# A change to a kernel

A Trainium2 kernel in raw Bass. Each change is traced through the code before it is run; then its result is given, and at the end why.

## The inputs

From the reference program:

~~~python
D_MODEL = 1024
BATCH = 1
SEQ = 256
DEPTH = 2
CHUNK = 64
Q_BLOCK = 128
EPS = 1e-6
N_EVEN = (DEPTH + 1) // 2
N_ODD = DEPTH // 2
A_HEADS = 8
A_NOPE = 64
A_ROPE = 32
A_V = 64
A_Q_LORA = 256
A_KV_LORA = 128
A_THETA = 10000.0
B_HEADS = 8
B_DH = 64
B_LEFT_CHUNKS = 8
B_BAND = B_LEFT_CHUNKS + 1
B_REL_CLIP = 128
EVEN_IN = A_Q_LORA + A_KV_LORA + A_ROPE + 3 * B_HEADS * B_DH
EVEN_MIX = A_HEADS * A_V + B_HEADS * B_DH
C_HEADS = 8
C_DH = 64
C_ROPE = C_DH // 4
ROPE_THETA = 500000.0
C_MIX = C_HEADS * 2 * C_DH
FF_DENSE = 2752
N_EXPERTS = 8
TOP_K = 2
FF_EXPERT = 3584
kernel_name = 'hybrid_mla_band_diffattn_moe_trunk'
_drawn_inputs = setup_inputs
def setup_inputs(seed: int = 0) -> dict:
    key = jax.random.key(seed)
    ks = iter(jax.random.split(key, 40))
    nrm = lambda shape, scale: jax.random.normal(next(ks), shape, jnp.float32) * scale
    gain = lambda shape: 1.0 + nrm(shape, 0.1)
    d = D_MODEL
    x = nrm((BATCH, SEQ, d), 1.0)
    positions = (jax.random.randint(next(ks), (BATCH, 1), 0, 8192, dtype=jnp.int32)
                 + jnp.arange(SEQ, dtype=jnp.int32)[None, :])
    return {
        'x': x,
        'positions': positions,
        'ev_norm_mix': gain((N_EVEN, d)),
        'ev_w_in': nrm((N_EVEN, d, EVEN_IN), d ** -0.5),
        'ev_g_cq': gain((N_EVEN, A_Q_LORA)),
        'ev_g_ckv': gain((N_EVEN, A_KV_LORA)),
        'ev_w_uq': nrm((N_EVEN, A_Q_LORA, A_HEADS, A_NOPE + A_ROPE), A_Q_LORA ** -0.5),
        'ev_w_ukv': nrm((N_EVEN, A_KV_LORA, A_HEADS, A_NOPE + A_V), A_KV_LORA ** -0.5),
        'ev_a_qnorm': gain((N_EVEN, A_NOPE + A_ROPE)),
        'ev_a_knorm': gain((N_EVEN, A_NOPE + A_ROPE)),
        'ev_b_qnorm': gain((N_EVEN, B_DH)),
        'ev_b_knorm': gain((N_EVEN, B_DH)),
        'ev_b_rel_bias': nrm((N_EVEN, B_HEADS, 2 * B_REL_CLIP + 1), 0.5),
        'ev_w_out': nrm((N_EVEN, EVEN_MIX, d), EVEN_MIX ** -0.5),
        'ev_norm_ff': gain((N_EVEN, d)),
        'ev_ff_gate': nrm((N_EVEN, d, FF_DENSE), d ** -0.5),
        'ev_ff_up': nrm((N_EVEN, d, FF_DENSE), d ** -0.5),
        'ev_ff_down': nrm((N_EVEN, FF_DENSE, d), FF_DENSE ** -0.5),
        'od_norm_mix': gain((N_ODD, d)),
        'od_w_qkv': nrm((N_ODD, d, 3 * C_MIX), d ** -0.5),
        'od_c_qnorm': gain((N_ODD, C_DH)),
        'od_c_knorm': gain((N_ODD, C_DH)),
        'od_lam_q1': nrm((N_ODD, C_DH), 0.1),
        'od_lam_k1': nrm((N_ODD, C_DH), 0.1),
        'od_lam_q2': nrm((N_ODD, C_DH), 0.1),
        'od_lam_k2': nrm((N_ODD, C_DH), 0.1),
        'od_c_subnorm': gain((N_ODD, 2 * C_DH)),
        'od_w_out': nrm((N_ODD, C_MIX, d), C_MIX ** -0.5),
        'od_norm_ff': gain((N_ODD, d)),
        'od_router': nrm((N_ODD, d, N_EXPERTS), d ** -0.5),
        'od_ex_gate': nrm((N_ODD, N_EXPERTS, d, FF_EXPERT), d ** -0.5),
        'od_ex_up': nrm((N_ODD, N_EXPERTS, d, FF_EXPERT), d ** -0.5),
        'od_ex_down': nrm((N_ODD, N_EXPERTS, FF_EXPERT, d), FF_EXPERT ** -0.5),
    }
def setup_inputs(seed=0):
    import zlib
    import numpy as np
    out = dict(_drawn_inputs(seed))
    spreads = {}
    factors = {'od_lam_k1': 8.0, 'od_lam_k2': 6.587}
    for name, (base, spread) in spreads.items():
        noise = np.random.default_rng([zlib.crc32(name.encode()), seed]).standard_normal(out[name].shape)
        drawn = base * np.exp(spread * noise) if base else spread * noise
        out[name] = __import__('jax').numpy.asarray(drawn.astype(out[name].dtype))
    for name, factor in factors.items():
        out[name] = (out[name] * factor).astype(out[name].dtype)
    return out
~~~

## The kernel

This version passes the check below. Parts that the changes do not touch are left out, as marked.

~~~python
import math
from contextlib import ExitStack
import numpy as np
import concourse.bass as bass
from concourse import mybir
F32 = mybir.dt.float32
F32R = mybir.dt.float32r
I32 = mybir.dt.int32
ALU = mybir.AluOpType
ACT = mybir.ActivationFunctionType
AX = mybir.AxisListType
P = 128
D = 1024
T = 256
TT = T // P
DC = D // P
CHUNK = 64
EPS = 1e-6
NEG = -1e30
A_HEADS, A_NOPE, A_ROPE, A_V, A_QL, A_KVL = 8, 64, 32, 64, 256, 128
A_QK = A_NOPE + A_ROPE
B_HEADS, B_DH, B_CLIP = 8, 64, 128
# ... lines 23 to 28 left out
C_HEADS, C_DH, C_ROPE = 8, 64, 16
# ... lines 30 to 32 left out
E = 8
FE = 3584
N = 512
RAW = 7
SPLIT = 3
# ... lines 38 to 45 left out
G_MIX0, G_FF0, G_MIX1, G_FF1 = 0, 8, 16, 24
G_C = 32
G_AQ, G_AK, G_BQ, G_BK, G_CQ, G_CK, G_SUB = 35, 36, 37, 38, 39, 40, 41
G_ROWS = 42
# ... lines 50 to 54 left out
NF = NF_A + NF_C
# ... lines 56 to 82 left out
STREAM = weight_stream()
DENSE = len(STREAM)
EXPERT = expert_stream()
AT = {item: n for n, item in enumerate(STREAM)}
NARROW = 4
WIDE_FROM = AT["gate", 0, 0]
# ... lines 89 to 111 left out
def trunk(nc, w, out):
    with ExitStack() as ctx:
# ... lines 114 to 116 left out
        def sem(name):
            return ctx.enter_context(nc.semaphore(name))
# ... lines 119 to 122 left out
        xT_hi = sb("xT_hi", [P, DC, T], F32R)
        xT_lo = sb("xT_lo", [P, DC, T], F32R)
# ... lines 125 to 132 left out
        eps = sb("eps", [P, 1])
        unread = sb("unread", [P, 1])
        freq = sb("freq", [P, NF])
        gain_rows = sb("gain_rows", [G_ROWS, P])
        gcol = sb("gcol", [P, G_ROWS])
        ga_rot = sb("ga_rot", [P, 2, A_ROPE])
        gc_rot = sb("gc_rot", [P, 2, C_ROPE])
        lamv = sb("lamv", [P, 4, C_DH])
        lams = sb("lams", [P, 8])
        pos_i = sb("pos_i", [P, TT], I32)
        pos_f = sb("pos_f", [P, TT])
        router = sb("router", [P, DC, E])
# ... lines 145 to 186 left out
        bias_rev = carve(tail, 0, B_HEADS, T)
# ... lines 188 to 199 left out
        qtc, ktc = carve(work, 6144, C_HEADS, T), carve(work, 8192, C_HEADS, T)
# ... lines 201 to 205 left out
        sil = carve(work, 8192, 2, N)
        prod = carve(work, 9216, 2, N)
        scaled = carve(work, 12288, 2, N)
        logits_T = carve(work, 0, T)[0:E, :]
        gate_t = carve(work, T, 16, TT, E)
# ... lines 211 to 214 left out
        ps = ctx.enter_context(nc.psum_tensor("ps", [P, 8, N], F32))
# ... lines 216 to 227 left out
        ex_down = w["od_ex_down"][0].rearrange("e (k p) n -> e p k n", p=P)
        landed = [sem(f"landed{r}") for r in range(RAW)]
        hi_ready = sem("hi_ready")
        lo_ready = sem("lo_ready")
# ... lines 232 to 238 stand in the diff
        rel_extended = sem("rel_extended")
        rel_stored = sem("rel_stored")
        bias_landed = sem("bias_landed")
        pool_chain = sem("pool_chain")
        gain_ones = sem("gain_ones")
        consts_ready = sem("consts_ready")
# ... lines 245 to 279 left out
        outputs_ready = sem("outputs_ready")
# ... lines 281 to 283 left out
        yT_ready = sem("yT_ready")
# ... lines 285 to 323 left out
            return x[:, 0:TT * C_HEADS].rearrange("p (t g) -> p t g", t=TT)[:, :, half * C_HEADS // 2:(half + 1) * C_HEADS // 2]
        def score_bank(unit):
            return SCORE_BANKS[unit % len(SCORE_BANKS)]
        def output_bank(layer, n):
# ... lines 328 to 334 stand in the diff
            return j * N, min(N, total - j * N)
        def blocks(bank, n=4):
            return ps[:, bank, 0:n * P].rearrange("p (a b) -> p a b", b=P)
        def gains(first, n, width):
            return gcol[:, first:first + n].unsqueeze(2).to_broadcast([P, n, width])
        def cT(x, t):
            return x[:, 0:3, t * P:(t + 1) * P]
# ... lines 342 to 348 stand in the diff
                    src, total = {"in": (w_in, EVEN_IN), "gate": (ff_gate, FF), "up": (ff_up, FF),
                                  "qkv": (w_qkv, 3 * C_MIX)}[kind]
                    a, m = cols(j, total)
# ... lines 352 to 356 left out
                if kind in ("out0", "out1"):
                    return [(w_out0 if kind == "out0" else w_out1)[:, 2 * u:2 * u + 2, :]]
                k = 4 * j + 2 * u
                if len(pieces(n)) == 2:
# ... lines 361 to 366 stand in the diff
                    sp.wait_ge(pv_done, A_HEADS + B_HEADS)
                for (r, a, m), src in zip(pieces(n), rows(n)):
                    k = src.shape[1]
                    dst = raw[0:r, raw_of(n), a:a + m].rearrange("p (k n) -> p k n", k=k)
                    sp.dma_start(dst, src).then_inc(landed[raw_of(n)], 16)
            def load_expert(i, e):
                for q, (kind, j, u) in enumerate(EXPERT):
                    sp.wait_ge(lo_ready, i * len(EXPERT) + DENSE + q - RAW + 1)
                    one = bass.ds(e, 1)
                    if kind == "down":
                        src = ex_down[one, :, 4 * j + 2 * u:4 * j + 2 * u + 2, :]
                    else:
                        src = (ex_gate if kind == "gate" else ex_up)[one, :, 4 * u:4 * u + 4, j * N:(j + 1) * N]
                    r = raw_of(DENSE + q)
                    dst = raw[:, r, :].rearrange("p (k n) -> p k n", k=2 if kind == "down" else 4)
                    sp.dma_start(dst, src.rearrange("e p k n -> p (e k) n")).then_inc(landed[r], 16)
            load_expert(0, 0)
            with sp.Fori(1, E) as i:
                load_expert(i, i)
            sp.wait_ge(routed, 1)
            n_over = sp.value_load(over_i[0:1, SPARE:SPARE + 1], min_val=0, max_val=SPARE)
            for s in range(SPARE):
                with sp.If(n_over > s):
                    e = sp.value_load(over_i[0:1, s:s + 1], min_val=0, max_val=E - 1)
                    load_expert(E + s, e)
            sp.wait_ge(scatter_read, 4 * (n_over + E))
            sp.dma_start(out[0].rearrange("(t p) d -> p t d", p=P), h[:, :, :]).then_inc(stored, 16)
            sp.wait_ge(stored, 16)
# ... lines 395 to 400 stand in the diff
            pool.wait_ge(pool_chain, 3)
            pool.affine_select(out=ident[:, :], in_=ident[:, :], compare_op=ALU.not_equal, fill=1.0,
                               base=0, pattern=[[-1, P]], channel_multiplier=1).then_inc(consts_ready, 1)
            pool.affine_select(out=tri[:, :], in_=tri[:, :], compare_op=ALU.is_gt, fill=0.0,
                               base=0, pattern=[[1, P]], channel_multiplier=-1).then_inc(consts_ready, 1)
# ... lines 406 to 412 stand in the diff
        n_consts = 6 + NF + 1
        @block.scalar
        def _(act):
            chain = [0]
            def link(ins):
# ... lines 418 to 446 stand in the diff
                    act.wait_ge(landed[raw_of(n)], 16 * landings(n))
                    if n >= SPLIT:
                        act.wait_ge(unit_used, n - SPLIT + 1)
                    for r, a, m in pieces(n):
                        ins = act.activation(w_hi[0:r, n % SPLIT, a:a + m], raw[0:r, raw_of(n), a:a + m], ACT.Copy)
                    ins.then_inc(hi_ready, 1)
                done[0] = max(done[0], end)
            def parts(c, dst, n=N):
                act.wait_ge(scaled_ready, c + 1)
                act.activation(dst, scaled[:, c % 2, 0:n].rearrange("p (a b) -> p a b", b=P), ACT.Copy).then_inc(parts_hi, 1)
            def norm_parts(k, c):
                for f in range(4):
                    t, half = divmod(f, 2)
                    parts(c + f, xT_hi[:, 4 * half:4 * half + 4, t * P:(t + 1) * P])
            def load_root_table():
                act.activation(unread[:, :], eps[:, :], ACT.Sqrt)
            def norm_roots(k):
                if k:
# ... lines 465 to 472 stand in the diff
                        act.wait_ge(xT_psum, 4 * k)
                    link(act.activation(xs[:, t, :], h[:, t, :], ACT.Square, accum_out=ssq[:, 2 * k + t:2 * k + t + 1]))
                    act.activation(root[:, 2 * k + t:2 * k + t + 1], ssq[:, 2 * k + t:2 * k + t + 1], ACT.Sqrt,
                                   scale=1.0 / D, bias=eps[:, 0:1]).then_inc(root_ready, 1)
            def project(kind, layer, u, total, chunks):
                for j in chunks:
                    a, m = cols(j, total)
                    n = AT[kind, j, 1]
                    split_to(n + SPLIT + 1 if kind != "in" else min(n + SPLIT + 1, AT["out0", 0, 0]))
                    act.wait_ge(unit_used, n + 1)
                    act.activation(u[:, 0, a:a + m], ps[:, 4 + 2 * (j % 2), 0:m], ACT.Copy).then_inc(proj_act[layer], 1)
            def turn_q(f, dst, rows, col):
                act.wait_ge(qk_psum, f + 1)
                act.activation(dst, blocks(f % 4)[0:rows], ACT.Copy, scale=gcol[0:rows, col:col + 1]).then_inc(q_turned, 1)
# ... lines 487 to 492 left out
            def turn_p(head, pt):
                act.wait_ge(p_psum, head + 1)
                if head >= 2:
                    act.wait_ge(pv_done, head - 1)
                act.activation(pt[:, head % 2, :], ps[:, 2 + head % 2, 0:384], ACT.Copy).then_inc(p_turned, 1)
            def turn_y(layer, half):
                for t in range(TT):
                    f = 2 * half + t
                    act.wait_ge(yT_psum, 4 * layer + f + 1)
                    scale = 1.0 if layer == 0 else gcol[:, G_SUB:G_SUB + 1]
                    act.activation(xT_hi[:, 4 * half:4 * half + 4, t * P:(t + 1) * P], blocks(f), ACT.Copy,
                                   scale=scale).then_inc(yT_hi, 1)
            norm_roots(0)
# ... lines 506 to 511 stand in the diff
            project("in", 0, u0, EVEN_IN, [0])
            act.wait_ge(proj_vec[0], 1)
            act.wait_ge(proj_act[0], 1)
            act.activation(sq_c, u0[:, :, 0:O_BQ], ACT.Square).then_inc(u_squared, 1)
            act.wait_ge(u_sums, 1)
            act.activation(rs[:, 0:2], ss[:, 0:2], ACT.Sqrt, scale=1.0 / A_QL, bias=eps[:, 0:1])
            act.activation(rs[:, 2:4], ss[:, 2:4], ACT.Sqrt, scale=1.0 / A_KVL, bias=eps[:, 0:1])
            act.activation(rs[:, 4:6], ss[:, 4:6], ACT.Sqrt, scale=1.0 / A_ROPE, bias=eps[:, 0:1]).then_inc(u_roots, 1)
# ... lines 520 to 522 left out
            act.wait_ge(unit_used, AT["uq", 0, 0] + 1)
            for t in range(TT):
                for m, (a, n) in enumerate(((0, 512), (512, 256))):
                    act.activation(qa[:, t, a:a + n], ps[:, 2 * t + m, 0:n], ACT.Copy).then_inc(up_act, 1)
            split_to(AT["ukv", 0, 0] + SPLIT + 1)
            act.wait_ge(up_act, 4)
            act.wait_ge(up_vec, 4)
            act.activation(sqa, qa.rearrange("p t (g d) -> p (t g) d", d=A_QK), ACT.Square)
            act.activation(sqk, kva.rearrange("p t (g d) -> p t g d", d=A_NOPE + A_V)[:, :, :, 0:A_NOPE],
                           ACT.Square).then_inc(a_squared, 1)
            split_to(AT["in", UP_AFTER, 0] + SPLIT + 1)
            act.wait_ge(a_sums, 1)
            act.activation(rs[:, 0:32], ss[:, 0:32], ACT.Sqrt, scale=1.0 / A_NOPE, bias=eps[:, 0:1])
            act.activation(rs[:, 32:48], ss[:, 32:48], ACT.Sqrt, scale=1.0 / A_ROPE, bias=eps[:, 0:1]).then_inc(a_roots, 1)
# ... lines 537 to 541 left out
            act.activation(rs[:, 48:80], ss[:, 48:80], ACT.Sqrt, scale=1.0 / B_DH, bias=eps[:, 0:1]).then_inc(u_roots, 1)
            project("in", 0, u0, EVEN_IN, range(UP_AFTER + 1, IN_J))
            for t in range(TT):
                for half in range(2):
                    turn_q(4 * t + 2 * half, qta[0:A_QK, 4 * half:4 * half + 4, t * P:(t + 1) * P], A_QK, G_AQ)
            for t in range(TT):
                turn_q(8 + 2 * t, qtb[:, :, t * P:(t + 1) * P], P, G_BQ)
            act.wait_ge(lam_sums, 1)
# ... lines 550 to 556 stand in the diff
                if i >= TURN_LAG:
                    turn_p(i - TURN_LAG, pt0)
            turn_y(0, 0)
            turn_y(0, 1)
            split_to(WIDE_FROM + SPLIT - 1)
            norm_roots(1)
            norm_parts(1, 6)
            split_to(WIDE_FROM + SPLIT)
            for j in range(FCH + 1):
                for t in range(TT):
                    if j < FCH:
                        split_to(AT["gate", j, t] + SPLIT + 1)
# ... lines 569 to 575 left out
                if j < FCH:
                    m = cols(j, FF)[1]
                    act.wait_ge(unit_used, AT["gate", j, 1] + 1)
# ... lines 579 to 582 left out
                    split_to(AT["up", j, 1] + SPLIT + 1)
            last_down = AT["qkv", 0, 0] - 1
            split_to(last_down + SPLIT)
            norm_roots(2)
            split_to(last_down + SPLIT + 1)
            norm_parts(2, 10)
            for m in range(2):
# ... lines 590 to 595 left out
                act.activation(part_groups(rs, m), part_groups(ss, m), ACT.Sqrt, scale=1.0 / C_DH, bias=eps[:, 0:1]).then_inc(u_roots, 1)
# ... lines 597 to 600 left out
            def square_outputs(half):
                act.wait_ge(outputs_ready, 4 + 2 * half + 2)
                act.activation(sqo[:, :, half * N:(half + 1) * N], xs[:, :, half * N:(half + 1) * N], ACT.Square).then_inc(o_squared, 1)
            def output_roots(half):
                act.wait_ge(o_sums, half + 1)
                act.activation(half_heads(rs, half), half_heads(ss, half), ACT.Sqrt, scale=1.0 / (2 * C_DH), bias=eps[:, 0:1]).then_inc(o_roots, 1)
# ... lines 607 to 620 left out
            def split_unit(i, q):
                r = raw_of(DENSE + q)
                act.wait_ge(landed[r], i * (16 * len(EXPERT) // RAW) + 16 * (DENSE_LANDINGS[r] + q // RAW + 1))
                act.wait_ge(unit_used, i * len(EXPERT) + DENSE + q - SPLIT + 1)
# ... lines 625 to 630 left out
            def outputs(i):
                act.wait_ge(unit_used, i * len(EXPERT) + DENSE)
                act.activation(ysb[:, 0:N], ps[:, 6, :], ACT.Copy).then_inc(y_act, 1)
            def expert(i, first_item=False):
                first = i * len(EXPERT) + DENSE
# ... lines 636 to 639 left out
                for q, (kind, j, u) in enumerate(EXPERT):
                    if q + SPLIT < len(EXPERT):
                        split_unit(i, q + SPLIT)
                    if kind == "gate" and u == 1:
                        if j >= 2:
                            act.wait_ge(prod_done, i * ECH + j - 1)
                        act.wait_ge(unit_used, first + q + 1)
# ... lines 647 to 673 left out
        def _(dve):
# ... lines 675 to 680 left out
            def split_to(end):
                for n in range(done[0], min(end, DENSE)):
                    dve.wait_ge(hi_ready, n + 1)
                    for r, a, m in pieces(n):
                        ins = dve.tensor_tensor(w_lo[0:r, n % SPLIT, a:a + m], raw[0:r, raw_of(n), a:a + m],
                                                w_hi[0:r, n % SPLIT, a:a + m].bitcast(F32), ALU.subtract)
                    ins.then_inc(lo_ready, 1)
                done[0] = max(done[0], end)
            def scale(c, bank, n, first):
                dve.tensor_tensor(scaled[:, c % 2, 0:n * P].rearrange("p (a b) -> p a b", b=P), blocks(bank, n),
                                  gains(first, n, P), ALU.mult).then_inc(scaled_ready, 1)
# ... lines 692 to 696 left out
            def norm_apply(k, first, c):
                for t in range(TT):
                    col = slice(2 * k + t, 2 * k + t + 1)
                    dve.wait_ge(root_ready, 2 * k + t + 1)
                    link(dve.reciprocal(rstd[:, col], root[:, col]))
                    dve.tensor_scalar(xs[:, t, :], h[:, t, :], rstd[:, col], None, ALU.mult).then_inc(xs_ready, 1)
                if k == 0:
                    turn_gains()
                for f in range(5):
                    if f < 4:
                        dve.wait_ge(xT_psum, 4 * k + f + 1)
                        if f >= 2:
                            dve.wait_ge(xT_ready, 4 * k + f - 1)
                        scale(c + f, f, 4, first + 4 * (f % 2))
                    if f >= 1:
                        t, half = divmod(f - 1, 2)
                        v = (slice(None), slice(4 * half, 4 * half + 4), slice(t * P, (t + 1) * P))
                        low_part(c + f - 1, xT_lo[v], xT_hi[v]).then_inc(xT_ready, 1)
# ... lines 715 to 720 left out
            def project(kind, layer, u, total, chunks):
                for j in chunks:
# ... lines 723 to 725 left out
                    dve.wait_ge(unit_used, n + 1)
                    dve.tensor_copy(u[:, 1, a:a + m], ps[:, 5 + 2 * (j % 2), 0:m]).then_inc(proj_vec[layer], 1)
# ... lines 728 to 734 left out
            def turn_k(f, dst, rows, col):
                dve.wait_ge(qk_psum, f + 1)
                dve.tensor_scalar(dst, blocks(f % 4)[0:rows], gcol[0:rows, col:col + 1], None, ALU.mult).then_inc(k_turned, 1)
# ... lines 738 to 748 left out
            def low_y(layer, half):
                for t in range(TT):
                    f = 2 * half + t
                    v = (slice(None), slice(4 * half, 4 * half + 4), slice(t * P, (t + 1) * P))
                    dve.wait_ge(yT_hi, 4 * layer + f + 1)
                    if layer == 0:
                        ins = dve.tensor_tensor(xT_lo[v], blocks(f), xT_hi[v].bitcast(F32), ALU.subtract)
                    else:
                        ins = dve.scalar_tensor_tensor(out=xT_lo[v], in0=blocks(f), scalar=gcol[:, G_SUB:G_SUB + 1],
                                                       in1=xT_hi[v].bitcast(F32), op0=ALU.mult, op1=ALU.subtract)
                    ins.then_inc(yT_ready, 1)
            def add_out(banks, last):
                dve.wait_ge(unit_used, last + 1)
                for n in range(4):
                    t, nn = divmod(n, 2)
                    dve.tensor_tensor(h[:, t, nn * N:(nn + 1) * N], h[:, t, nn * N:(nn + 1) * N],
                                      ps[:, banks[n], :], ALU.add).then_inc(h_ready, 1)
# ... lines 766 to 772 stand in the diff
            for t in range(TT):
                ins = dve.tensor_scalar(angle[:, t, :], freq[:, :], pos_f[:, t:t + 1], None, ALU.mult)
            link(ins)
            dve.tensor_scalar(turns[:, 0, :, :], angle[:, :, :], 1.0 / (2 * math.pi), None, ALU.mult)
# ... lines 777 to 781 left out
                                               in1=angle[:, :, :], op0=ALU.mult, op1=ALU.add)
            link(ins)
            for part in (TURN_2, TURN_3):
                link(dve.scalar_tensor_tensor(out=trig[:, :, :, :], in0=turns[:, :, :, :], scalar=-part,
# ... lines 786 to 803 stand in the diff
            for head in range(B_HEADS):
                dve.tensor_tensor(bias[:, head, :], reversed_keys(head, 0, T), mask[:, P:384], ALU.add)
            project("in", 0, u0, EVEN_IN, [0])
            dve.wait_ge(u_squared, 1)
# ... lines 808 to 815 left out
            for t in range(TT):
                dve.scalar_tensor_tensor(out=kr[:, t, :], in0=u0[:, t, O_KR:O_BQ], scalar=rs[:, 4 + t:5 + t],
                                         in1=ga_rot[:, 1, :], op0=ALU.mult, op1=ALU.mult)
            for t in range(TT):
                dve.wait_ge(c_psum, t + 1)
                scale(4 + t, t, 3, G_C)
# ... lines 822 to 824 left out
            dve.wait_ge(unit_used, AT["ukv", 0, 0] + 1)
            for t in range(TT):
                for m in range(2):
                    dve.tensor_copy(kva[:, t, m * N:(m + 1) * N], ps[:, 4 + 2 * t + m, :]).then_inc(up_vec, 1)
            split_to(AT["ukv", 0, 0] + SPLIT + 1)
            dve.wait_ge(a_squared, 1)
            dve.tensor_reduce(ss[:, 0:16], sqa[:, :, 0:A_NOPE], AX.X, ALU.add)
            dve.tensor_reduce(ss[:, 16:32].rearrange("p (t g) -> p t g", t=TT), sqk, AX.X, ALU.add)
            dve.tensor_reduce(ss[:, 32:48], sqa[:, :, A_NOPE:A_QK], AX.X, ALU.add).then_inc(a_sums, 1)
            split_to(AT["in", UP_AFTER, 0] + SPLIT + 1)
# ... lines 835 to 850 left out
            def turn_mla_keys(t):
                for half in range(2):
                    turn_k(4 * t + 2 * half + 1, kta[0:A_QK, 4 * half:4 * half + 4, t * P:(t + 1) * P], A_QK, G_AK)
            def tables(first, n, groups):
                return [trig[:, m, :, first:first + n].unsqueeze(2).to_broadcast([P, TT, groups, n]) for m in (1, 0)]
            cos, sin = tables(0, NF_A, A_HEADS)
            rotate(q4[:, :, :, A_NOPE:A_NOPE + NF_A], q4[:, :, :, A_NOPE + NF_A:A_QK], cos, sin, rot_a)
            rotate(kr[:, :, 0:NF_A], kr[:, :, NF_A:A_ROPE], trig[:, 1, :, 0:NF_A], trig[:, 0, :, 0:NF_A], rot_k)
            dve.tensor_copy(kh[:, :, :, A_NOPE:A_QK], kr.unsqueeze(2).to_broadcast([P, TT, A_HEADS, A_ROPE])).then_inc(qk_normed, 1)
            dve.wait_ge(u_squared, 2)
            dve.tensor_reduce(ss[:, 48:80].rearrange("p (t g) -> p t g", t=TT),
                              sq_b.rearrange("p t (g d) -> p t g d", d=B_DH), AX.X, ALU.add).then_inc(u_sums, 1)
# ... lines 863 to 865 left out
            for t in range(TT):
                heads = u0[:, t, O_BQ:O_BV].rearrange("p (g d) -> p g d", d=B_DH)
                ins = dve.tensor_tensor(heads, heads, rs[:, 48 + 16 * t:64 + 16 * t].unsqueeze(2).to_broadcast([P, 16, B_DH]), ALU.mult)
# ... lines 869 to 871 left out
            for t in range(TT):
                turn_k(8 + 2 * t + 1, ktb[:, :, t * P:(t + 1) * P], P, G_BK)
            def head_outputs(layer, g):
                per, width, step = (2, 2 * C_DH, 2) if layer else (4, A_V, 1)
                first = g * per
                dve.wait_ge(pv_done, 16 * layer + first + per)
                if not layer:
                    link(dve.reciprocal(rinv[:, first:first + per, :], psum_l[:, first:first + per, :]))
                n = per * width
                r = rinv[:, first * step:(first + per) * step, :].rearrange("p (k s) t -> p s t k", s=step)[:, 0]
                bank = output_bank(layer, first)[0]
                dve.tensor_tensor(xs[:, :, g * n:(g + 1) * n].rearrange("p t (k d) -> p t k d", d=width),
                                  ps[:, bank, 0:TT * n].rearrange("p (t k d) -> p t k d", t=TT, d=width),
# ... lines 885 to 892 stand in the diff
                    row = bias[:, u - A_HEADS, :]
                    added, factor = [(0, P, row[:, P:T]), (P, T, row)], B_DH ** -0.5
                scores(u, u, s0, u % S0, factor, added, u - S0 if u >= S0 else None)
                if u in (10, 14):
                    head_outputs(0, (u - 10) // 4)
            for g in (2, 3):
# ... lines 899 to 905 stand in the diff
            for j in range(FCH + 1):
                for t in range(TT):
                    if j < FCH:
                        split_to(AT["gate", j, t] + SPLIT + 1)
                    if j >= 1:
# ... lines 911 to 913 left out
                        if m % P:
                            v = (slice(0, m % P), whole, slice(t * P, (t + 1) * P))
                            dve.tensor_tensor(hT_lo[v], ps[0:m % P, 3, whole * P:(whole + 1) * P], hT_hi[v].bitcast(F32), ALU.subtract)
                        v = (slice(None), slice(0, whole), slice(t * P, (t + 1) * P))
                        dve.tensor_tensor(hT_lo[v], blocks(3, whole), hT_hi[v].bitcast(F32), ALU.subtract).then_inc(ff_hT, 1)
                if j < FCH:
                    m = cols(j, FF)[1]
                    split_to(AT["up", j, 0] + SPLIT + 1)
                    dve.wait_ge(unit_used, AT["up", j, 1] + 1)
# ... lines 923 to 925 left out
                    split_to(AT["up", j, 1] + SPLIT + 1)
            last_down = AT["qkv", 0, 0] - 1
            split_to(last_down + SPLIT)
            add_out([4, 5, 6, 7], last_down)
            norm_apply(2, G_MIX1, 10)
            split_to(last_down + SPLIT + 1)
# ... lines 932 to 977 left out
            def output_norm(half):
# ... lines 979 to 985 left out
                dve.tensor_tensor(heads, heads, r.unsqueeze(3).to_broadcast([P, TT, C_HEADS // 2, 2 * C_DH]), ALU.mult).then_inc(y_ready, 1)
# ... lines 987 to 1010 left out
            dve.tensor_copy(logits_T[:, :], ps[0:E, 4, 0:T]).then_inc(logits_copied, 1)
# ... lines 1012 to 1071 left out
            def gathered(i):
                for half in range(2):
                    dve.wait_ge(gather_psum, 2 * i + half + 1)
                    dve.tensor_tensor(scaled[:, half, :].rearrange("p (a b) -> p a b", b=P), blocks(2 + half),
                                      gains(G_FF1 + 4 * half, 4, P), ALU.mult).then_inc(scaled_ready, 1)
# ... lines 1077 to 1081 left out
            def outputs(i):
                dve.wait_ge(unit_used, i * len(EXPERT) + DENSE)
                dve.tensor_copy(ysb[:, N:D], ps[:, 7, :]).then_inc(y_vec, 1)
            def add_scattered(i, n):
                t, nn = divmod(n, 2)
# ... lines 1087 to 1089 left out
            def expert(i, first_item=False):
                first = i * len(EXPERT) + DENSE
# ... lines 1092 to 1095 left out
                for q, (kind, j, u) in enumerate(EXPERT):
# ... lines 1097 to 1111 left out
                    if kind == "up" and u == 1:
                        dve.wait_ge(silu_done, i * ECH + j + 1)
                        dve.wait_ge(unit_used, first + q + 1)
# ... lines 1115 to 1132 left out
        def _(pe):
            def split(n):
                pe.wait_ge(lo_ready, n + 1)
                k = {"uq": 2, "ukv": 1, "out0": 2, "out1": 2, "down": 2}.get(STREAM[n][0], 4)
                m = pieces(n)[0][2] if len(pieces(n)) == 1 else 2 * D
                return [x[:, n % SPLIT, 0:m].rearrange("p (k n) -> p k n", k=k) for x in (w_hi, w_lo)]
            def product(out, x_hi, x_lo, hi, lo, start, stop):
                pe.matmul(out, x_hi, hi, start=start, stop=False)
                pe.matmul(out, x_hi, lo, start=False, stop=False)
                return pe.matmul(out, x_lo, hi, start=False, stop=stop)
# ... lines 1143 to 1149 left out
            def project(layer, kind, total, k, chunks):
                for j in chunks:
                    m = cols(j, total)[1]
                    for u in range(2):
                        hi, lo = split(AT[kind, j, u])
                        for t in range(TT):
# ... lines 1156 to 1159 left out
                            elif u == 0 and j >= 2:
                                pe.wait_ge((proj_act if t == 0 else proj_vec)[layer], j - 1)
                            tok = slice(t * P, (t + 1) * P)
# ... lines 1163 to 1166 left out
                        ins.then_inc(unit_used, 1)
# ... lines 1168 to 1181 left out
            def scores(unit, q, k):
# ... lines 1183 to 1186 left out
                pe.matmul(ps[:, b, P:384], q(1), k(T), start=True, stop=True).then_inc(scores_psum, 1)
            def turn_p(head, ready, count, s, slot):
                pe.wait_ge(ready, count)
                if head >= 2:
                    pe.wait_ge(p_turned, head - 1)
                for n in range(3):
                    ins = pe.transpose(ps[:, 2 + head % 2, n * P:(n + 1) * P], s[:, slot, n * P:(n + 1) * P], ident[:, :])
                ins.then_inc(p_psum, 1)
            def weigh_values(layer, n, pt, v, width):
                head = 16 * layer + n
                bank, at = output_bank(layer, n)
                per = 2 if layer else 4
                pe.wait_ge(p_turned, head + 1)
                if n % per == 0 and n >= 2 * per:
                    pe.wait_ge(outputs_ready, 4 * layer + n // per - 1)
                p = pt[:, head % 2, :]
                out0, out1 = (ps[:, bank, a:a + width] for a in at)
                pe.matmul(out0, p[:, 0:P], v(0), start=True, stop=True)
# ... lines 1205 to 1211 stand in the diff
                        pe.wait_ge(outputs_ready, 2 * half + 2)
                    for t in range(TT):
                        for n in range(4):
# ... lines 1215 to 1233 stand in the diff
            norm_turn(0)
            project(0, "in", EVEN_IN, 0, range(UP_AFTER))
            pe.wait_ge(c_ready, TT)
            hi, lo = split(AT["uq", 0, 0])
            for t in range(TT):
                for m, (a, n) in enumerate(((0, 512), (512, 256))):
                    for c in range(2):
                        ins = product(ps[:, 2 * t + m, 0:n], cT(hT_hi, t)[:, c, :], cT(hT_lo, t)[:, c, :],
                                      hi[:, c, a:a + n], lo[:, c, a:a + n], c == 0, c == 1)
            ins.then_inc(unit_used, 1)
            hi, lo = split(AT["ukv", 0, 0])
            for t in range(TT):
                pe.wait_ge(proj_act[0], t + 1)
                pe.wait_ge(proj_vec[0], t + 1)
                for m in range(2):
                    ins = product(ps[:, 4 + 2 * t + m, :], cT(hT_hi, t)[:, 2, :], cT(hT_lo, t)[:, 2, :],
                                  hi[:, 0, m * N:(m + 1) * N], lo[:, 0, m * N:(m + 1) * N], True, True)
            ins.then_inc(unit_used, 1)
            project(0, "in", EVEN_IN, 0, range(UP_AFTER, IN_J))
            pe.wait_ge(qk_normed, 1)
            for t in range(TT):
                for half in range(2):
                    for m, src in enumerate((qa, ka)):
                        turn_heads(4 * t + 2 * half + m,
                                   lambda n: src[:, t, (4 * half + n) * A_QK:(4 * half + n + 1) * A_QK], A_QK)
            pe.wait_ge(qk_normed, 2)
            for t in range(TT):
                for m, first in enumerate((O_BQ, O_BK)):
                    turn_heads(8 + 2 * t + m, lambda n: u0[:, t, first + n * P:first + (n + 1) * P], P)
# ... lines 1263 to 1284 left out
            for j in range(FCH + 1):
                for part, kind in enumerate(("gate", "up")):
                    for u in range(2):
                        if j < FCH:
                            m = cols(j, FF)[1]
                            hi, lo = split(AT[kind, j, u])
                            for t in range(TT):
# ... lines 1292 to 1297 left out
                                tok = slice(t * P, (t + 1) * P)
# ... lines 1299 to 1302 left out
                            ins.then_inc(unit_used, 1)
# ... lines 1304 to 1312 left out
                if j >= 1:
                    pe.wait_ge(ff_hT, TT * j)
                    for k in range(4 * (j - 1), min(4 * j, FK)):
                        if k % 2 == 0:
                            hi, lo = split(AT["down", j - 1, k % 4 // 2])
                        r = min(P, FF - k * P)
                        for n in range(4):
                            t, nn = divmod(n, 2)
                            tok, col = slice(t * P, (t + 1) * P), slice(nn * N, (nn + 1) * N)
                            ins = product(ps[:, 4 + n, :], hT_hi[0:r, k % 4, tok], hT_lo[0:r, k % 4, tok],
                                          hi[0:r, k % 2, col], lo[0:r, k % 2, col], k == 0, k == FK - 1)
                        if k % 2 == 1:
                            ins.then_inc(unit_used, 1)
# ... lines 1326 to 1372 left out
            def scatter(i):
# ... lines 1374 to 1376 left out
                for n in range(4):
                    t, nn = divmod(n, 2)
                    pe.matmul(ps[:, 2 + n, :], wselT[:, t, :], ysb[:, nn * N:(nn + 1) * N], start=True, stop=True).then_inc(scatter_psum, 1)
            def expert(i, first_item=False):
                first = i * len(EXPERT) + DENSE
                def turn(j):
                    pe.wait_ge(prod_done, i * ECH + j + 1)
                    if j >= 2:
                        pe.wait_ge(hT_ready, i * ECH + j - 1)
                    elif not first_item:
                        pe.wait_ge(scatter_read, 4 * (i - 1) + 2 + j + 1)
                    if j == ECH - 1:
                        pe.wait_ge(wselT_ready, i + 1)
                    for n in range(4):
                        ins = pe.transpose(ps[:, 4 + j % 2, n * P:(n + 1) * P], prod[:, j % 2, n * P:(n + 1) * P], ident[:, :])
                    ins.then_inc(turn_done, 1)
                pe.wait_ge(xg_ready, 2 * i + 2)
                for q, (kind, j, u) in enumerate(EXPERT):
# ... lines 1395 to 1398 left out
                    pe.wait_ge(lo_ready, first + q + 1)
                    k = (DENSE + q) % SPLIT
                    hi, lo = w_hi[:, k, :], w_lo[:, k, :]
                    if kind == "down":
                        for c in range(2):
                            for nn in range(2):
                                col = slice(c * D + nn * N, c * D + (nn + 1) * N)
                                ins = product(ps[:, 6 + nn, :], hT_hi[:, 2 * u + c, 0:P], hT_lo[:, 2 * u + c, 0:P], hi[:, col], lo[:, col],
                                              j == 0 and u == 0 and c == 0, j == ECH - 1 and u == 1 and c == 1)
                    else:
# ... lines 1409 to 1413 left out
                        for c in range(4):
                            col = slice(c * N, (c + 1) * N)
                            ins = product(ps[:, bank, :], xT_hi[:, 4 * u + c, 0:P], xT_lo[:, 4 * u + c, 0:P], hi[:, col], lo[:, col],
                                          u == 0 and c == 0, u == 1 and c == 3)
                    ins.then_inc(unit_used, 1)
# ... lines 1419 to 1440 left out
        def _(pool):
# ... lines 1442 to 1444 left out
            for head in range(B_HEADS):
                shifted = bass.AP(rel_scratch.tensor, head * 384 + 1, [[1, P], [1, T]])
                pool.dma_start(bias_rev[:, head, :], shifted).then_inc(bias_landed, 16)
# ... lines 1448 to 1468 left out
~~~

## The check

Each version is built for the chip and then run in the instruction-level simulator with its race detector on. The run must end, and the outputs must be finite and agree with the reference within bounds. A version can fail by a data race, a semaphore race, a deadlock, NaN or inf, wrong values, a read of memory that it has not written, or a refusal by the build. The simulator fills memory that was never written with NaN and refuses most reads of bytes that still belong to an earlier tile. The race detector takes semaphore waits and drains, with what follows from them, as order. Queue order serves between TensorE's matmuls and transposes, except in the row-tile case below; on another engine it does not order a compute instruction's write after an earlier compute instruction's read, whatever the distance. It also counts as data races, when nothing orders them, two engines on one PSUM bank and 32-partition quadrant, reads included; two matmuls from different row tiles of one tiling mode into one bank and quadrant; and two Pool instructions in which different Q7 cores both read or both write the same 16 partitions, the cores being counted from each operand's start partition. A wait on an engine's compute instruction covers its earlier compute instructions. Most reads of SBUF or PSUM bytes last written under another tensor's name are refused, padding included.

## Change 1, to the kernel above

~~~diff
--- before.py
+++ after.py
@@ -232,7 +232,8 @@
         unit_used = sem("unit_used")
         scaled_ready = sem("scaled_ready")
         parts_hi = sem("parts_hi")
-        x_landed = sem("x_landed")
+        x_landed = [sem("x_landed0"), sem("x_landed1")]
+        pos_landed = sem("pos_landed")
         gains_landed = sem("gains_landed")
         rows_landed = sem("rows_landed")
         rel_landed = sem("rel_landed")
@@ -328,7 +329,7 @@
             per, width = (2, 2 * C_DH) if layer else (4, A_V)
             return 4 + n // per % 2, [t * per * width + n % per * width for t in range(TT)]
         n_gains = 17
-        n_rows = 10
+        n_rows = 9
         IN_J = -(-EVEN_IN // N)
         QKV_J = 3 * C_MIX // N
         def cols(j, total):
@@ -342,7 +343,23 @@
         block = ctx.enter_context(nc.Block())
         @block.sync
         def _(sp):
-            sp.dma_start(h[:, :, :], w["x"][0].rearrange("(t p) d -> p t d", p=P)).then_inc(x_landed, 16)
+            for t in range(TT):
+                sp.dma_start(h[:, t, :], w["x"][0, t * P:(t + 1) * P, :]).then_inc(x_landed[t], 16)
+            sp.wait_ge(gain_ones, 1)
+            for first, name in ((G_MIX0, "ev_norm_mix"), (G_FF0, "ev_norm_ff"), (G_MIX1, "od_norm_mix"), (G_FF1, "od_norm_ff")):
+                sp.dma_start(gain_rows[first:first + DC, :], w[name][0].rearrange("(k p) -> k p", p=P)).then_inc(gains_landed, 16)
+            sp.dma_start(gain_rows[G_C:G_C + 2, :], w["ev_g_cq"][0].rearrange("(k p) -> k p", p=P)).then_inc(gains_landed, 16)
+            sp.dma_start(gain_rows[G_C + 2:G_C + 3, :], w["ev_g_ckv"]).then_inc(gains_landed, 16)
+            sp.dma_start(gain_rows[G_SUB:G_SUB + 1, :], w["od_c_subnorm"]).then_inc(gains_landed, 16)
+            def head_gains():
+                for row, name in ((G_AQ, "ev_a_qnorm"), (G_AK, "ev_a_knorm")):
+                    sp.dma_start(gain_rows[row:row + 1, 0:A_NOPE], w[name][:, 0:A_NOPE]).then_inc(gains_landed, 16)
+                for row, name in ((G_BQ, "ev_b_qnorm"), (G_BK, "ev_b_knorm")):
+                    for m in range(2):
+                        sp.dma_start(gain_rows[row:row + 1, m * B_DH:(m + 1) * B_DH], w[name]).then_inc(gains_landed, 16)
+                for row, name in ((G_CQ, "od_c_qnorm"), (G_CK, "od_c_knorm")):
+                    for m in range(2):
+                        sp.dma_start(gain_rows[row:row + 1, m * C_DH + C_ROPE:(m + 1) * C_DH], w[name][:, C_ROPE:C_DH]).then_inc(gains_landed, 16)
             def rows(n):
                 kind, j, u = STREAM[n]
                 if kind in ("in", "gate", "up", "qkv"):
@@ -361,6 +378,8 @@
                     return [ff_down[k * P:(k + 1) * P, :].unsqueeze(1), ff_down[(k + 1) * P:FF, :].unsqueeze(1)]
                 return [ff_down[k * P:(k + 2) * P, :].rearrange("(k p) n -> p k n", p=P)]
             for n in range(DENSE):
+                if n == 1:
+                    head_gains()
                 if before(n) is not None:
                     sp.wait_ge(lo_ready, before(n) + 1)
                 elif raw_of(n) >= NARROW:
@@ -395,6 +414,7 @@
         @block.gpsimd
         def _(pool):
             pool.memset(gain_rows[:, :], 1.0).then_inc(gain_ones, 1)
+            pool.memset(eps[:, :], EPS).then_inc(consts_ready, 1)
             pool.memset(ident[:, :], 0.0).then_inc(pool_chain, 1)
             pool.memset(tri[:, :], 1.0).then_inc(pool_chain, 1)
             pool.memset(mask[:, :], 0.0).then_inc(pool_chain, 1)
@@ -406,7 +426,6 @@
             pool.memset(mask[0:CHUNK, CHUNK:P], NEG).then_inc(consts_ready, 1)
             pool.memset(mask[0:CHUNK, 384 - CHUNK:384], NEG).then_inc(consts_ready, 1)
             pool.memset(ones[:, :], 1.0).then_inc(consts_ready, 1)
-            pool.memset(eps[:, :], EPS).then_inc(consts_ready, 1)
             for f in range(NF):
                 pool.memset(freq[:, f:f + 1], float(FREQ[f])).then_inc(consts_ready, 1)
             pool.iota(slots_i[:, :], pattern=[[1, P]], base=0, channel_multiplier=0).then_inc(consts_ready, 1)
@@ -418,29 +437,16 @@
                 chain[0] += 1
                 ins.then_inc(act_chain, 1)
                 act.wait_ge(act_chain, chain[0])
-            act.wait_ge(gain_ones, 1)
-            for first, name in ((G_MIX0, "ev_norm_mix"), (G_FF0, "ev_norm_ff"), (G_MIX1, "od_norm_mix"), (G_FF1, "od_norm_ff")):
-                act.dma_start(gain_rows[first:first + DC, :], w[name][0].rearrange("(k p) -> k p", p=P)).then_inc(gains_landed, 16)
-            act.dma_start(gain_rows[G_C:G_C + 2, :], w["ev_g_cq"][0].rearrange("(k p) -> k p", p=P)).then_inc(gains_landed, 16)
-            act.dma_start(gain_rows[G_C + 2:G_C + 3, :], w["ev_g_ckv"]).then_inc(gains_landed, 16)
-            act.dma_start(gain_rows[G_SUB:G_SUB + 1, :], w["od_c_subnorm"]).then_inc(gains_landed, 16)
-            for row, name in ((G_AQ, "ev_a_qnorm"), (G_AK, "ev_a_knorm")):
-                act.dma_start(gain_rows[row:row + 1, 0:A_NOPE], w[name][:, 0:A_NOPE]).then_inc(gains_landed, 16)
-            for row, name in ((G_BQ, "ev_b_qnorm"), (G_BK, "ev_b_knorm")):
-                for m in range(2):
-                    act.dma_start(gain_rows[row:row + 1, m * B_DH:(m + 1) * B_DH], w[name]).then_inc(gains_landed, 16)
-            for row, name in ((G_CQ, "od_c_qnorm"), (G_CK, "od_c_knorm")):
-                for m in range(2):
-                    act.dma_start(gain_rows[row:row + 1, m * C_DH + C_ROPE:(m + 1) * C_DH], w[name][:, C_ROPE:C_DH]).then_inc(gains_landed, 16)
-            act.dma_start(pos_i[:, :], w["positions"][0].rearrange("(t p) -> p t", p=P)).then_inc(rows_landed, 16)
+            act.dma_start(pos_i[:, :], w["positions"][0].rearrange("(t p) -> p t", p=P)).then_inc(pos_landed, 16)
             act.dma_start(rel[:, 0:2 * B_CLIP + 1], w["ev_b_rel_bias"][0]).then_inc(rel_landed, 16)
-            for m, name in enumerate(("ev_a_qnorm", "ev_a_knorm")):
-                act.dma_start(ga_rot[:, m, :], w[name][0, A_NOPE:A_QK].partition_broadcast(P)).then_inc(rows_landed, 16)
-            for m, name in enumerate(("od_c_qnorm", "od_c_knorm")):
-                act.dma_start(gc_rot[:, m, :], w[name][0, 0:C_ROPE].partition_broadcast(P)).then_inc(rows_landed, 16)
-            for m, name in enumerate(("od_lam_q1", "od_lam_k1", "od_lam_q2", "od_lam_k2")):
-                act.dma_start(lamv[:, m, :], w[name][0].partition_broadcast(P)).then_inc(rows_landed, 16)
-            act.dma_start(router[:, :, :], w["od_router"][0].rearrange("(k p) e -> p k e", p=P)).then_inc(rows_landed, 16)
+            def load_rows():
+                for m, name in enumerate(("ev_a_qnorm", "ev_a_knorm")):
+                    act.dma_start(ga_rot[:, m, :], w[name][0, A_NOPE:A_QK].partition_broadcast(P)).then_inc(rows_landed, 16)
+                for m, name in enumerate(("od_c_qnorm", "od_c_knorm")):
+                    act.dma_start(gc_rot[:, m, :], w[name][0, 0:C_ROPE].partition_broadcast(P)).then_inc(rows_landed, 16)
+                for m, name in enumerate(("od_lam_q1", "od_lam_k1", "od_lam_q2", "od_lam_k2")):
+                    act.dma_start(lamv[:, m, :], w[name][0].partition_broadcast(P)).then_inc(rows_landed, 16)
+                act.dma_start(router[:, :, :], w["od_router"][0].rearrange("(k p) e -> p k e", p=P)).then_inc(rows_landed, 16)
             done = [0]
             def split_to(end):
                 for n in range(done[0], min(end, DENSE)):
@@ -465,8 +471,8 @@
                     load_root_table()
                 for t in range(TT):
                     if k == 0:
-                        act.wait_ge(x_landed, 16)
-                        act.wait_ge(consts_ready, n_consts)
+                        act.wait_ge(x_landed[t], 16)
+                        act.wait_ge(consts_ready, 1)
                     else:
                         act.wait_ge(h_ready, 4 * (k - 1) + 2 * (t + 1))
                     if k:
@@ -506,6 +512,8 @@
             split_to(1)
             norm_parts(0, 0)
             split_to(SPLIT)
+            load_rows()
+            act.wait_ge(rows_landed, 16 * n_rows)
             act.activation(router_hi[:, :, :], router[:, :, :], ACT.Copy).then_inc(router_split, 1)
             act.wait_ge(angles_ready, 1)
             act.activation(trig[:, :, :, :], turns[:, :, :, :], ACT.Sin).then_inc(trig_ready, 1)
@@ -550,7 +558,7 @@
             act.activation(lams[:, 2:4], lams[:, 0:2], ACT.Exp).then_inc(lam_exps, 1)
             out0 = AT["out0", 0, 0]
             for i in range(A_HEADS + B_HEADS + TURN_LAG):
-                if i in (3, 6, 9):
+                if i in (4, 7, 10):
                     split_to(out0 + i // 3)
                 if i < A_HEADS + B_HEADS:
                     exponentials(i, i, s0, i % S0)
@@ -766,7 +774,7 @@
             dve.wait_ge(rel_landed, 16)
             dve.tensor_copy(rel[:, 2 * B_CLIP + 1:384],
                             rel[:, 2 * B_CLIP:2 * B_CLIP + 1].to_broadcast([B_HEADS, 383 - 2 * B_CLIP])).then_inc(rel_extended, 1)
-            dve.wait_ge(rows_landed, 16 * n_rows)
+            dve.wait_ge(pos_landed, 16)
             dve.wait_ge(consts_ready, n_consts)
             dve.tensor_copy(slots_f[:, :], slots_i[:, :])
             link(dve.tensor_copy(pos_f[:, :], pos_i[:, :]))
@@ -786,18 +794,18 @@
                                               in1=trig[:, :, :, :], op0=ALU.mult, op1=ALU.add))
             link(dve.tensor_scalar(trig[:, 1, :, :], trig[:, 1, :, :], math.pi / 2, None, ALU.add))
             dve.tensor_scalar(turns[:, :, :, :], trig[:, :, :, :], PI_BELOW, -PI_BELOW, ALU.min, ALU.max).then_inc(angles_ready, 1)
+            norm_apply(0, G_MIX0, 0)
+            st = bias_rev.ap[0][0]
+            def reversed_keys(head, first, n):
+                last = bias_rev[:, head, T - 1 - first:T - first]
+                return bass.AP(last.tensor, last.offset, [[st, P], [-1, n]])
+            split_to(SPLIT)
             for m in range(2):
                 ins = dve.tensor_tensor(lamv[:, 2 * m, :], lamv[:, 2 * m, :], lamv[:, 2 * m + 1, :], ALU.mult)
             link(ins)
             for m in range(2):
                 ins = dve.tensor_reduce(lams[:, m:m + 1], lamv[:, 2 * m, :], AX.X, ALU.add)
             ins.then_inc(lam_sums, 1)
-            norm_apply(0, G_MIX0, 0)
-            st = bias_rev.ap[0][0]
-            def reversed_keys(head, first, n):
-                last = bias_rev[:, head, T - 1 - first:T - first]
-                return bass.AP(last.tensor, last.offset, [[st, P], [-1, n]])
-            split_to(SPLIT)
             dve.wait_ge(router_split, 1)
             dve.tensor_tensor(router_lo[:, :, :], router[:, :, :], router_hi[:, :, :].bitcast(F32), ALU.subtract).then_inc(router_split, 1)
             dve.wait_ge(bias_landed, 16 * B_HEADS)
@@ -885,8 +893,8 @@
                                   r.unsqueeze(3).to_broadcast([P, TT, per, width]), ALU.mult).then_inc(outputs_ready, 1)
             out0 = AT["out0", 0, 0]
             for u in range(A_HEADS + B_HEADS):
-                if u in (3, 6, 9):
-                    split_to(out0 + u // 3)
+                if u in (6, 9, 12):
+                    split_to(out0 + u // 3 - 1)
                 if u < A_HEADS:
                     added, factor = [(0, 384, mask[:, :])], A_QK ** -0.5
                 else:
@@ -899,7 +907,7 @@
                 head_outputs(0, g)
             low_y(0, 0)
             low_y(0, 1)
-            split_to(WIDE_FROM + SPLIT - 1)
+            split_to(WIDE_FROM + 2)
             add_out([4, 5, 6, 7], AT["out0", 0, DC // 2 - 1])
             norm_apply(1, G_FF0, 6)
             split_to(WIDE_FROM + SPLIT)
@@ -1205,7 +1213,7 @@
                 pe.matmul(out1, p[:, P:2 * P], v(0), start=True, stop=False)
                 pe.matmul(out1, p[:, 2 * P:384], v(1), start=False, stop=True).then_inc(pv_done, 1)
             def out_projection(layer):
-                for half in range(2):
+                def turn(half):
                     if layer:
                         pe.wait_ge(y_ready, half + 1)
                     else:
@@ -1215,19 +1223,21 @@
                             c = 4 * half + n
                             ins = pe.transpose(ps[:, 2 * half + t, n * P:(n + 1) * P], xs[:, t, c * P:(c + 1) * P], ident[:, :])
                         ins.then_inc(yT_psum, 1)
-                    if half == 0:
-                        pe.wait_ge(outputs_ready, 4 * layer + 4)
-                    pe.wait_ge(yT_ready, 4 * layer + 2 * half + 2)
-                    for u in (2 * half, 2 * half + 1):
-                        hi, lo = split(AT[f"out{layer}", 0, u])
-                        for c in range(2):
-                            k = 2 * u + c
-                            for n in range(4):
-                                t, nn = divmod(n, 2)
-                                tok, col = slice(t * P, (t + 1) * P), slice(nn * N, (nn + 1) * N)
-                                ins = product(ps[:, 4 + n, :], xT_hi[:, k, tok], xT_lo[:, k, tok], hi[:, c, col], lo[:, c, col],
-                                              k == 0, k == DC - 1)
-                        ins.then_inc(unit_used, 1)
+                turn(0)
+                pe.wait_ge(outputs_ready, 4 * layer + 4)
+                for u in range(DC // 2):
+                    if u == 1:
+                        turn(1)
+                    pe.wait_ge(yT_ready, 4 * layer + 2 * (u // 2) + 2)
+                    hi, lo = split(AT[f"out{layer}", 0, u])
+                    for c in range(2):
+                        k = 2 * u + c
+                        for n in range(4):
+                            t, nn = divmod(n, 2)
+                            tok, col = slice(t * P, (t + 1) * P), slice(nn * N, (nn + 1) * N)
+                            ins = product(ps[:, 4 + n, :], xT_hi[:, k, tok], xT_lo[:, k, tok], hi[:, c, col], lo[:, c, col],
+                                          k == 0, k == DC - 1)
+                    ins.then_inc(unit_used, 1)
             pe.wait_ge(consts_ready, n_consts)
             pe.wait_ge(gains_landed, 16 * n_gains)
             pe.transpose(ps[:, 7, 0:G_ROWS], gain_rows[:, :], ident[0:G_ROWS, 0:G_ROWS]).then_inc(gains_turned, 1)
~~~

### Trace

1. The hunks in order, no judgement yet.
 - Semaphores: `x_landed` becomes a list of two, and `pos_landed` is new.
 - `n_rows` goes from 10 to 9.
 - SP: x is loaded as two DMAs into `h[:, t, :]`. The gain DMAs move here behind `gain_ones`, and `head_gains()` is issued at n == 1.
 - Pool: the `eps` memset moves up and is now the first `consts_ready` increment.
 - ACT: the gain DMAs are removed. The position DMA increments `pos_landed`. The DMAs for `ga_rot`, `gc_rot`, `lamv` and `router` go into `load_rows()`.
 - ACT `norm_roots(0)` waits on `x_landed[t]` and on `consts_ready` 1.
 - ACT calls `load_rows()` and waits on `rows_landed` after `split_to(SPLIT)`.
 - ACT attention loop: the splits are at i = 4, 7, 10.
 - DVE: the early wait is now `pos_landed`. The `lamv` arithmetic moves behind `norm_apply(0)` and `split_to(SPLIT)`.
 - DVE attention loop: the splits are at u = 6, 9, 12. One `split_to` end is rewritten as `WIDE_FROM + 2`.
 - PE: `out_projection` issues the second half's transposes (banks 2 and 3) after unit 0.

2. x landing. `h[:, 0, :]` takes tokens 0 to 127 and `h[:, 1, :]` takes tokens 128 to 255, the same layout as the former rearrange. ACT waits on `x_landed[t]` before the Square of half t. DVE reads `h[:, t, :]` after `root_ready` 2k+t+1, and that increment comes after ACT's wait for half t. Each list semaphore counts a single DMA, so 16 has one meaning. Closed by `act.wait_ge(x_landed[t], 16)`.

3. Gains. The first group is 4 + 1 + 1 + 1 = 7 DMAs. `head_gains` is 2 + 4 + 4 = 10. The total of 17 equals `n_gains`. Could a DMA write run against Pool's memset of `gain_rows`? `sp.wait_ge(gain_ones, 1)` stands before all of them. Could SP block before `head_gains`? It is called at n == 1, right after unit 0's load. PE reads `gain_rows` only after 16 * 17 = 272. No cycle shows, since Pool's memset waits on nothing.

4. `consts_ready` at 1. Could another increment meet ACT's wait in place of `eps`? The next increments are the affine_selects, behind `pool.wait_ge(pool_chain, 3)`. Those `pool_chain` memsets follow the `eps` memset on Pool, and a wait on an engine's compute instruction covers its earlier compute instructions. So `eps` is always the increment that reaches 1. The total is unchanged, because the memset only moved. ACT's root activation uses `eps[:, 0:1]` after that wait. The `eps` read is ordered.

5. Positions. DVE waits `pos_landed` 16, then copies `pos_i`. That semaphore has one DMA, so this read is covered.

6. The rows group. `load_rows` issues 2 + 2 + 4 + 1 = 9 DMAs, so 16 * 9 = 144 is the full count. ACT's order is:
 - `split_to(SPLIT)`, which raises `hi_ready` to 3;
 - `load_rows()`, which issues the DMAs that write `lamv`;
 - `act.wait_ge(rows_landed, 16 * n_rows)`;
 - `router_hi` with `router_split` to 1.
 ACT's own read of `router` is covered.

7. DVE's reads of the same group. The old `dve.wait_ge(rows_landed, 16 * n_rows)` is gone. Which later DVE wait stands in for it before `lamv` is touched? DVE's order is:
 - `pos_landed`, `consts_ready`, the angle work, `angles_ready`;
 - `norm_apply(0, G_MIX0, 0)`, whose printed waits are `root_ready` 1 and 2, `xT_psum` up to 4 and `xT_ready` up to 2;
 - `split_to(SPLIT)`, whose waits are `hi_ready` 1, 2, 3;
 - `dve.tensor_tensor(lamv[:, 2 * m, :], lamv[:, 2 * m, :], lamv[:, 2 * m + 1, :], ALU.mult)` for m = 0, 1;
 - the reduces into `lams`;
 - only then `dve.wait_ge(router_split, 1)`.

8. Does `hi_ready` 3 carry the landing? ACT raises it on the last activation of unit 2, before `load_rows()` is called. It therefore says nothing even about the issue of the `lamv` DMAs. `root_ready` and the scaled/parts handshakes of `norm_parts(0, 0)` also precede `load_rows()`. The helpers `turn_gains` and `low_part` lie in left-out lines. Even so, everything ACT signals inside `norm_apply(0)` is earlier than the DMA issue. A hidden wait on `rows_landed` inside `norm_apply(0)` would also be circular. ACT reaches `load_rows()` only after `norm_parts(0, 0)`, whose last part waits for the fourth `scaled_ready`, and that comes from inside DVE's own `norm_apply(0)`, at f = 3, after `turn_gains`. No such wait is credited.

9. By hand at the join: ACT finishes unit 2 and `hi_ready` = 3. ACT then issues two `ga_rot`, two `gc_rot` and four `lamv` DMAs. DVE meanwhile subtracts unit 2 and goes straight on to `lamv`. The Trainium skill's DMA page puts about 2 µs of fixed cost on a DMA and says that only the full semaphore count means the data has landed. DVE waits for no such count. The DMA writes of `lamv` and the DVE reads, and DVE's write back into `lamv[:, 0, :]` and `lamv[:, 2, :]`, are unordered in both directions. This is a read against a write and a write against a write on SBUF. If DVE is early it reads bytes that nothing has written, and if late the values are right; the missing order is there either way.

10. Other users of the rows. `ga_rot` and DVE's read of `router` come after `dve.wait_ge(router_split, 1)`, which follows ACT's `rows_landed` wait. They are covered. Only the `lamv` block sits in front of it.

11. Attention splits. On ACT, 4//3, 7//3 and 10//3 give ends out0+1, +2 and +3, as 3, 6, 9 did. On DVE, 6//3-1, 9//3-1 and 12//3-1 give the same three ends, issued later. ACT's unit n needs `unit_used` n - 2. For out0+2 that is out0, meaning all units before out0 are used, and these do not depend on attention. No cycle follows. `WIDE_FROM + 2` equals `WIDE_FROM + SPLIT - 1` with SPLIT = 3.

12. `out_projection`. Unit 0 waits `yT_ready` 4*layer+2. At u = 1 `turn(1)` transposes into banks 2 and 3, and units 2 and 3 wait for 4*layer+4. For layer 0, `outputs_ready` 4 is waited for before unit 0. That implies every `pv_done`, hence every `p_turned`, so ACT has left banks 2 and 3. Products go to banks 4 to 7. ACT writes `xT_hi` chunks 4 to 7 while PE reads chunks 0 to 3, so they are disjoint. `yT_psum` still counts f = 0 to 3 in order. This holds up.

13. Weighing. Steps 2 to 5 and 10 to 12 leave no fault. Steps 7 to 9 leave one: the moved `lamv` multiply has neither `rows_landed` nor `router_split` in front of it. The missing order exists on every schedule. NaN, or a read of unwritten bytes, depends on timing and comes from the same fault. The forecast is a data race on `lamv` between the ACT-issued DMAs and DVE.

Verdict before the run: it fails with a data race (chance of passing: 4 in 100).

### Result

The version failed with a data race.

~~~text
RaceCondition: Single-core race (core 0)
READ(lamv) without proper synchronization with prior op WRITE(lamv) that updates rows_landed to 80, but this READ only waited on rows_landed >= 0. The prior op is SDMA packets on HWDGE queue of Activation (qActDynamicHW) engines 0,1,2,3,4,5,6,7,8,9,10,11,12,13,14,15 (#6 on engine 0).
Prior Instruction I-1256 : ACT DMACopy out=[dt.float32@lamv_set:[[256, 128], [1, 64]]] in=[dt.float32@in_od_lam_q1_dram_set:[[0, 128], [1, 64]]] queue=qActDynamicHW mode=Copy oob_is_err=True cce_op=AluOpType.bypass single_packet=False ant_dge_precooked=True  update:S[rows_landed]+=16
Current Instruction I-2912 : DVE TensorTensor out=[dt.float32@lamv_set:[[256, 128], [1, 64]]] in=[dt.float32@lamv_set:[[256, 128], [1, 64]], dt.float32@lamv_set+64:[[256, 128], [1, 64]]] op=AluOpType.mult 
~~~

## Trying a fix

Steps 7 to 9 found this fault. I-2912 is DVE's `lamv` multiply, with `rows_landed` waited to 0; I-1256 is ACT's `od_lam_q1` DMA, the fifth in `load_rows()`, hence 80. DVE needs the full 16 * 9 = 144 before the block, which covers all four rows.

~~~diff
--- before.py
+++ after.py
@@ -801,4 +801,5 @@
                 return bass.AP(last.tensor, last.offset, [[st, P], [-1, n]])
             split_to(SPLIT)
+            dve.wait_ge(rows_landed, 16 * n_rows)
             for m in range(2):
                 ins = dve.tensor_tensor(lamv[:, 2 * m, :], lamv[:, 2 * m, :], lamv[:, 2 * m + 1, :], ALU.mult)
~~~

The wait for 144 orders both the reads and the write back of `lamv` after every row DMA. No cycle arises: ACT reaches `load_rows()` once `norm_parts(0, 0)` and `split_to(SPLIT)` are done, and DVE has by then supplied all they need. Nine DMAs reach exactly 144. The residual risk is a fault in left-out lines, such as a reader in `turn_gains`, that this race hid. Chance of passing: 90 in 100.

The patched version passed the check.

The pass confirms that the added wait closes the reported race and that no further fault shows in the simulator; the patched version was not run on a chip. It cures the fault and keeps the change. DVE now also waits for the `ga_rot`, `gc_rot` and `router` DMAs, because they share `rows_landed`. The `lamv` block could instead stand after `dve.wait_ge(router_split, 1)` (not run). No hunk was run alone, so none is proven by itself.

## Why change 1 failed

The deciding rule is in the Trainium skill's DMA page: only the full semaphore count means that all data has landed. Before the change, `dve.wait_ge(rows_landed, 16 * n_rows)` with `n_rows = 10` stood ahead of the `lamv` block and asked for all ten DMAs. A chip would be exposed too: the multiply could read stale bytes, or a late DMA could overwrite its product (not run).

The trace in hindsight. The forecast before the run was right. Steps 7 and 8 decided it, and they hold. Step 8 rested partly on the left-out `turn_gains` and `low_part`, but excluded a hidden `rows_landed` wait because it would be circular; the message agrees. The failed run by itself settles only the pair it names. The patched version still has the split orders, the `eps` move, the x landing and the `out_projection` reorder, so its pass supports steps 2 to 5, 11 and 12 in the simulator, taken together. It does not test step 10, because the added wait stands before those reads of `ga_rot` and `router` as well; that step rests on the code, where `dve.wait_ge(router_split, 1)` follows ACT's full wait.

To carry over. When DMAs are moved on a queue, or a consumer's wait for them is replaced by one for a narrower semaphore, check for each buffer of the old group that its first read and its first write on every engine, the issuing one included, unless ordered before the DMAs are issued, still come after a wait for the full count, directly or through a signal raised after that wait.
